# A change to a kernel

A Trainium2 kernel in raw Bass for eight cores. Each change is traced through the code before it is run; then its result is given, and at the end why.

## The inputs

From the reference program:

~~~python
D_MODEL = 1024
BATCH = 8
SEQ = 2048
DEPTH = 2
RET_HEADS = 4
RET_DK = D_MODEL // RET_HEADS
RET_DV = 2 * RET_DK
RET_CHUNK = 128
ROPE_BASE = 10000.0
HGRN_HEADS = 8
HGRN_DK = D_MODEL // HGRN_HEADS
HGRN_DV = D_MODEL // HGRN_HEADS
HGRN_CHUNK = 64
LB_FLOOR = 1e-30
FNET_GROUPS = 4
FNET_WIDTH = D_MODEL
FNET_GROUP_DIM = FNET_WIDTH // FNET_GROUPS
D_FF = 2816
CONV_W = 3
N_BRANCH = 3
EPS = 1e-6
RET_QK_W = RET_HEADS * RET_DK
RET_V_W = RET_HEADS * RET_DV
HGRN_K_W = HGRN_HEADS * HGRN_DK
HGRN_V_W = HGRN_HEADS * HGRN_DV
D_IN = 2 * RET_QK_W + 2 * RET_V_W + 3 * HGRN_K_W + 2 * HGRN_V_W + FNET_WIDTH + N_BRANCH * D_MODEL
def setup_inputs(seed: int = 0) -> dict:
    key = jax.random.key(seed)
    ks = jax.random.split(key, 14)
    f32 = jnp.float32
    def nrm(k, shape, fan_in):
        return jax.random.normal(k, shape, f32) * (fan_in ** -0.5)
    x = jax.random.normal(ks[0], (BATCH, SEQ, D_MODEL), f32)
    positions = jnp.tile(jnp.arange(SEQ, dtype=jnp.int32)[None, :], (BATCH, 1))
    norm_w = 1.0 + 0.05 * jax.random.normal(ks[1], (DEPTH, 4, D_MODEL), f32)
    w_in = nrm(ks[2], (DEPTH, D_MODEL, D_IN), D_MODEL)
    hgrn_lb_logits = jax.random.normal(ks[3], (2, DEPTH, HGRN_K_W), f32)
    hgrn_norm_w = 1.0 + 0.05 * jax.random.normal(ks[4], (DEPTH, HGRN_DV), f32)
    w_ret_o = nrm(ks[5], (DEPTH, RET_V_W, D_MODEL), RET_V_W)
    w_hgrn_o = nrm(ks[6], (DEPTH, HGRN_V_W, D_MODEL), HGRN_V_W)
    w_fnet = nrm(ks[7], (DEPTH, FNET_WIDTH, D_MODEL), FNET_WIDTH)
    w_out = nrm(ks[8], (DEPTH, D_MODEL, D_MODEL), D_MODEL)
    w_up = nrm(ks[9], (DEPTH, D_MODEL, 2 * D_FF), D_MODEL)
    conv_w = nrm(ks[10], (DEPTH, CONV_W, 2 * D_FF), CONV_W)
    conv_b = 0.01 * jax.random.normal(ks[11], (DEPTH, 2 * D_FF), f32)
    w_down = nrm(ks[12], (DEPTH, D_FF, D_MODEL), D_FF)
    return {"x": x, "positions": positions, "norm_w": norm_w, "w_in": w_in,
            "hgrn_lb_logits": hgrn_lb_logits, "hgrn_norm_w": hgrn_norm_w,
            "w_ret_o": w_ret_o, "w_hgrn_o": w_hgrn_o, "w_fnet": w_fnet, "w_out": w_out,
            "w_up": w_up, "conv_w": conv_w, "conv_b": conv_b, "w_down": w_down}
~~~

## The kernel

This version passes the check below. Parts that the changes do not touch are left out, as marked.

~~~python
import contextlib
import numpy as np
import concourse.bass as bass
import concourse.mybir as mybir
from concourse.bass_utils import run_bass_kernel_spmd
F32 = mybir.dt.float32
BF16 = mybir.dt.bfloat16
I32 = mybir.dt.int32
AF = mybir.ActivationFunctionType
ALU = mybir.AluOpType
D = 1024
S = 2048
DEPTH = 2
DFF = 2816
DIN = 15360
NT = 16
NG = 4
EPSV = 1e-6
C_RQ, C_RK, C_RV, C_RG, C_HQ, C_HZF, C_HZB, C_HI, C_HG, C_FU, C_GA = 0, 1024, 2048, 4096, 6144, 7168, 8192, 9216, 10240, 11264, 12288
# ... lines 20 to 26 left out
NPRM = 388
# ... lines 28 to 30 left out
class Steps:
    def __init__(self, sem, known, names):
        self.sem, self.known, self.names, self.n = sem, known, names, 0
    def step(self, *name):
        self.n += 1
        self.names[name] = self.n
        return self.sem, 1
    def here(self, *name):
        self.names[name] = self.n
    def after(self, *name):
        return self.sem, (self.known[name] if self.known else 1)
    def mine(self):
        return self.sem, self.n
class Ring:
    def __init__(self, tiles, sems):
        self.tiles, self.sems, self.k = tiles, sems, 0
    def load(self):
        self.k += 1
        return self.sems[(self.k - 1) % len(self.sems)], 16
    def tile(self, k):
        return self.tiles[k % len(self.tiles)]
    def landed(self, k):
        return self.sems[k % len(self.sems)], 16 * (k // len(self.sems) + 1)
def program(nc, known, names, nlayers):
    dx = nc.dram_tensor("x", [S, D], F32, kind="ExternalInput").ap()
    dpos = nc.dram_tensor("pos", [1, S], I32, kind="ExternalInput").ap()
    dnw = nc.dram_tensor("norm_w", [DEPTH * 4, D], F32, kind="ExternalInput").ap()
    dwin = nc.dram_tensor("w_in", [DEPTH, D, DIN], F32, kind="ExternalInput").ap()
    dwro = nc.dram_tensor("w_ret_o", [DEPTH, 2048, D], F32, kind="ExternalInput").ap()
    dwho = nc.dram_tensor("w_hgrn_o", [DEPTH, D, D], F32, kind="ExternalInput").ap()
    dwfn = nc.dram_tensor("w_fnet", [DEPTH, D, D], F32, kind="ExternalInput").ap()
    dwout = nc.dram_tensor("w_out", [DEPTH, D, D], F32, kind="ExternalInput").ap()
    dwup = nc.dram_tensor("w_up", [DEPTH, D, 2 * DFF], F32, kind="ExternalInput").ap()
    dwdn = nc.dram_tensor("w_down", [DEPTH, DFF, D], F32, kind="ExternalInput").ap()
# ... lines 65 to 71 stand in the diff
    es = contextlib.ExitStack()
    def sem(name):
        return es.enter_context(nc.semaphore(name))
    pe = Steps(sem("pe_done"), known and known["pe"], names["pe"])
    act = Steps(sem("act_done"), known and known["act"], names["act"])
    dve = Steps(sem("dve_done"), known and known["dve"], names["dve"])
    def tile(name, off, shape, dt):
        n = 1
        for d in shape:
            n *= d
        assert off % 4 == 0 and SB0 + off + n * (2 if dt == BF16 else 4) <= SB_END, (name, off, shape)
        t = nc.alloc_sbuf_tensor_at(name, [128, n], dt, offset=SB0 + off)[:]
        if len(shape) > 1:
            ax = " ".join("d%d" % i for i in range(len(shape)))
            t = t.rearrange("p (%s) -> p %s" % (ax, ax), **{"d%d" % i: shape[i] for i in range(len(shape) - 1)})
        return t
    class Map:
        def __init__(self, off):
            self.off = off
        def __call__(self, name, shape, dt):
            n = 2 if dt == BF16 else 4
            for d in shape:
                n *= d
# ... lines 95 to 101 stand in the diff
    def wcols(w, c0, n):
        return w.rearrange("(c p) n -> p c n", p=128)[:, :, c0:c0 + n]
    def rows(d):
        return d.rearrange("(t p) d -> p t d", p=128)
    def four(t):
        return t.rearrange("p (a b) -> p a b", a=4)
    m = Map(0)
    ident = m("ident", [128], BF16)
    onesb = m("onesb", [128], BF16)
    maskf = m("maskf", [128], I32)
    maskb = m("maskb", [128], I32)
    epsb = m("epsb", [1], F32)
    prm = m("prm", [NPRM], F32)
    hp = m("hp", [3, 2, 8], F32)
    cst32 = m("cst32", [512], F32)
    assert m.off <= 6144
    XNT_B = 6144
    MRG_B = XNT_B + 32768
    POOL_B = MRG_B + 65536
    xnT = tile("xnT", XNT_B, [8, S], BF16)
    merged = tile("merged", MRG_B, [8, S], F32)
    m = Map(POOL_B)
    n_nwb = m("n_nwb", [D], F32)
    n_xb = [m("n_xb%d" % i, [D], F32) for i in range(4)]
    n_junk = m("n_junk", [D], F32)
    n_xnb = [m("n_xnb%d" % i, [8, 128], BF16) for i in range(4)]
    n_sc = m("n_sc", [4, 4], F32)
    m = Map(POOL_B)
    r_pi = m("r_pi", [S], I32)
    r_pf = m("r_pf", [S], F32)
    r_u1 = m("r_u1", [S], F32)
    r_cos = m("r_cos", [S], F32)
    r_sin = m("r_sin", [S], F32)
    m = Map(POOL_B)
    r_qT = m("r_qT", [2, S], BF16)
    r_kT = m("r_kT", [2, S], BF16)
# ... lines 138 to 149 left out
    ra = m.off
# ... lines 151 to 154 left out
    r_wro = tile("r_wro", ra + 8192, [4, D], BF16)
    r_wga = Ring([tile("r_wga%d" % i, ra + 2048 * i, [8, 128], BF16) for i in range(4)], [sem("r_wga_in%d" % i) for i in range(4)])
    m = Map(POOL_B)
    h_e0 = m("h_e0", [2, 8], F32)
    h_e1 = m("h_e1", [2, 8], F32)
    h_hoT = m("h_hoT", [8, S], BF16)
    h_q = [m("h_q%d" % d, [S], BF16) for d in range(2)]
    h_k = [m("h_k%d" % d, [S], BF16) for d in range(2)]
    h_V = m("h_V", [NT, 128], BF16)
    h_Sbf = [m("h_Sbf%d" % d, [NT, 128], BF16) for d in range(2)]
    h_gate = m("h_gate", [S], BF16)
# ... lines 166 to 170 left out
    htmp = m.off
    h_q32 = m("h_q32", [512], F32)
    h_sgq = m("h_sgq", [512], F32)
    h_SG = [m("h_SG%d" % d, [512], F32) for d in range(2)]
    h_K = [m("h_K%d" % d, [512], F32) for d in range(2)]
    h_B = [m("h_B%d" % d, [512], F32) for d in range(2)]
    h_D = [m("h_D%d" % d, [512], F32) for d in range(2)]
    h_td = [m("h_td%d" % d, [4], F32) for d in range(2)]
    hend = m.off
    m = Map(htmp)
    h_kTt = [m("h_kTt%d" % d, [NT, 128], BF16) for d in range(2)]
    h_rstd = m("h_rstd", [512], F32)
    h_tq = m("h_tq", [512], F32)
    h_sqb = m("h_sqb", [512], BF16)
# ... lines 185 to 205 stand in the diff
    o_yb = [m("o_yb%d" % i, [D], F32) for i in range(4)]
    o_sc = m("o_sc", [4, 8], F32)
    o_mb = [m("o_mb%d" % i, [8, 128], BF16) for i in range(2)]
    o_w = m("o_w", [8, D], BF16)
    u_actT = tile("u_actT", MRG_B, [22, S], BF16)
    m = Map(MRG_B + 22 * S * 2)
    u_wdn = m("u_wdn", [22, D], BF16)
    uend = m.off
    u_raw = [m("u_raw%d" % i, [S + 2], F32) for i in range(2)]
    u_hc = [m("u_hc%d" % i, [S], F32) for i in range(2)]
    u_w = Ring([m("u_w%d" % i, [8, 128], BF16) for i in range(2)], [sem("u_w_in%d" % i) for i in range(2)])
    m = Map(uend)
    d_nwb = m("d_nwb", [D], F32)
    d_xb = [m("d_xb%d" % i, [D], F32) for i in range(3)]
    d_yb = [m("d_yb%d" % i, [D], F32) for i in range(3)]
    d_sc = m("d_sc", [3, 8], F32)
    cst_in, prm_in = Ring([cst32], [sem("cst_in")]), Ring([prm], [sem("prm_in")])
    nwb_in = Ring([None], [sem("nwb_in")])
# ... lines 224 to 230 stand in the diff
    d_st = Ring(d_yb, [sem("d_st%d" % i) for i in range(3)])
    def x_of(l):
        return rows(dx) if l == 0 else rows(dxs)
    def nk(l, ni):
        return 2 * l + (1 if ni else 0)
    def before_norm(l, ni):
        return ("o", l) if ni else ("u", l - 1)
    def norm_sp(e, l, ni):
        w = before_norm(l, ni)
        if w[1] >= 0:
            e.wait_ge(*dve.after("end", *w))
            ring = o_st if ni else d_st
            for i in range(min(len(ring.sems), ring.k)):
                e.wait_ge(*ring.landed(ring.k - 1 - i))
        e.dma_start(out=n_nwb, in_=dnw[l * 4 + ni:l * 4 + ni + 1, :].partition_broadcast(128)).then_inc(*nwb_in.load())
        src = rows(dxs) if ni else x_of(l)
        for t in range(NT):
            if t >= 4:
                e.wait_ge(*dve.after("xn", l, ni, t - 4))
            e.dma_start(out=n_xb[t % 4], in_=src[:, t, :]).then_inc(*nx_in.load())
    def norm_act(e, l, ni):
# ... lines 252 to 255 left out
        k0 = nk(l, ni) * NT
        def square(t):
            i = t % 4
            e.wait_ge(*act.mine())
            e.activation(out=n_junk, in_=n_xb[i], func=AF.Square, accum_out=n_sc[:, i, 0:1])._wait_ge(*nx_in.landed(k0 + t)).then_inc(*act.step("sq", l, ni, t))
            e.activation(out=n_sc[:, i, 1:2], in_=n_sc[:, i, 0:1], func=AF.Sqrt, scale=1.0 / D, bias=epsb)._wait_ge(*act.mine()).then_inc(*act.step("ms", l, ni, t))
        square(0)
        square(1)
        for t in range(NT):
            if t + 2 < NT:
                square(t + 2)
            e.activation(out=xnT[:, :, t * 128:(t + 1) * 128], in_=psb, func=AF.Copy)._wait_ge(*pe.after("tr", l, ni, t)).then_inc(*act.step("xnT", l, ni, t))
        act.here("end", "n", l, ni)
    def norm_dve(e, l, ni):
        e.wait_ge(*nwb_in.landed(4 * l + (2 if ni else 0)))
# ... lines 271 to 274 left out
        for t in range(NT):
# ... lines 276 to 279 left out
            e.scalar_tensor_tensor(out=n_xnb[i].rearrange("p a b -> p (a b)"), in0=n_xb[i], scalar=n_sc[:, i, 2:3], in1=n_nwb, op0=ALU.mult, op1=ALU.mult)._wait_ge(*dve.mine()).then_inc(*dve.step("xn", l, ni, t))
        dve.here("end", "n", l, ni)
    def norm_pe(e, l, ni):
# ... lines 283 to 286 left out
        for t in range(NT):
            if t >= 1:
                e.wait_ge(*act.after("xnT", l, ni, t - 1))
# ... lines 290 to 295 left out
    def ret_sp(e, l):
        e.wait_ge(*dve.after("end", "n", l, 0))
        e.dma_start(out=r_pi, in_=dpos[0:1, :].partition_broadcast(128)).then_inc(*pos_in.load())
    def ret_pool(e, l):
        e.wait_ge(*dve.after("end", "n", l, 0))
        for h in range(4):
            if h > 0:
                e.wait_ge(*pe.after("g", l, h - 1, 3, 3))
            e.dma_start(out=r_wq, in_=wcols(dwin[l], C_RQ + h * 256, 256)).then_inc(*wqk_in.load())
            e.dma_start(out=r_wk, in_=wcols(dwin[l], C_RK + h * 256, 256)).then_inc(wqk_in.sems[0], 16)
            if h > 0:
                e.wait_ge(*pe.after("y", l, h - 1, 3, 7))
            e.dma_start(out=r_wv, in_=wcols(dwin[l], C_RV + h * 512, 512)).then_inc(*wv_in.load())
            e.dma_start(out=r_mask, in_=dmask[h, :, :]).then_inc(*mask_in.load())
            e.wait_ge(*pe.after("qk", l, h, 1, 3))
            e.dma_start(out=r_wg, in_=wcols(dwin[l], C_RG + h * 512, 512)).then_inc(*wg_in.load())
# ... lines 312 to 318 left out
    def ret_pe(e, l):
        e.wait_ge(*act.after("end", "n", l, 0))
        for h in range(4):
# ... lines 322 to 350 left out
            for g in range(NG):
                gs = slice(g * 512, (g + 1) * 512)
# ... lines 353 to 427 left out
    def ret_dve(e, l):
# ... lines 429 to 432 left out
        e.tensor_tensor(out=r_pf, in0=r_u1, in1=r_pf, op=ALU.subtract)._wait_ge(*dve.mine()).then_inc(*dve.step("ang", l, 0))
        e.tensor_scalar(out=r_u1, in0=r_u1, scalar1=0.25, scalar2=None, op0=ALU.add)._wait_ge(*dve.mine()).then_inc(*dve.step("u2", l))
        e.wait_ge(*dve.mine())
        e.tensor_scalar(out=r_pf, in0=r_u1, scalar1=MAGIC, scalar2=MAGIC, op0=ALU.add, op1=ALU.subtract)._wait_ge(*act.after("sin", l)).then_inc(*dve.step("rnd2", l))
        e.tensor_tensor(out=r_pf, in0=r_u1, in1=r_pf, op=ALU.subtract)._wait_ge(*dve.mine()).then_inc(*dve.step("ang", l, 1))
        e.wait_ge(*act.after("cos", l))
        for h in range(4):
            if h > 0:
                e.wait_ge(*pe.after("sc", l, h - 1, 3, 15))
            for i in range(2):
                dst = (r_qT, r_kT)[i]
                for g in range(NG):
                    gs = slice(g * 512, (g + 1) * 512)
# ... lines 446 to 456 left out
            for g in range(NG):
                gs = slice(g * 512, (g + 1) * 512)
                for j in range(NT):
                    off = 1920 - 128 * j + 512 * g
# ... lines 461 to 472 left out
        for c in range(8):
            for g in range(NG):
                gs = slice(g * 512, (g + 1) * 512)
# ... lines 476 to 508 left out
    def hgrn_pe(e, l):
        e.wait_ge(*act.after("end", "r", l))
        e.wait_ge(*dve.after("end", "r", l))
        for h in range(8):
# ... lines 513 to 550 left out
            def scores(c):
                c0 = c * 128
                ab = bank4(6 + c % 2)
# ... lines 554 to 559 left out
            for c in range(NT):
                g = c // 4
                cs = slice(c * 128, (c + 1) * 128)
# ... lines 563 to 566 left out
                ob = bank4(g % 2)[:, c % 4, :]
# ... lines 568 to 586 left out
        for c in range(8):
# ... lines 588 to 590 left out
            for g in range(NG):
                gs = slice(g * 512, (g + 1) * 512)
# ... lines 593 to 601 left out
    def hgrn_act(e, l):
# ... lines 603 to 608 left out
        for h in range(8):
            for g in range(NG):
                gs = slice(g * 512, (g + 1) * 512)
# ... lines 612 to 654 left out
        for c in range(8):
            for g in range(NG):
# ... lines 657 to 659 left out
                e.activation(out=h_sgt, in_=ps[2 + g % 2], func=AF.Sigmoid)._wait_ge(*pe.after("hga", l, c, g)).then_inc(*act.step("hsga", l, c, g))
        act.here("end", "h", l)
    def hgrn_dve(e, l):
# ... lines 663 to 667 left out
        else:
            e.tensor_tensor(out=h_e0, in0=h_e0, in1=h_e1, op=ALU.add)._wait_ge(*act.after("e1", l)).then_inc(*dve.step("esum", l))
            e.reciprocal(out=h_e0, in_=h_e0)._wait_ge(*dve.mine()).then_inc(*dve.step("erec", l))
            e.tensor_tensor(out=hp[:, 0, :, :], in0=h_e1, in1=h_e0, op=ALU.mult)._wait_ge(*dve.mine()).then_inc(*dve.step("lb", l))
        e.tensor_scalar(out=hp[:, 1, :, :], in0=hp[:, 0, :, :], scalar1=-1.0, scalar2=1.0, op0=ALU.mult, op1=ALU.add)._wait_ge(*dve.mine()).then_inc(*dve.step("lb1", l))
        e.tensor_scalar(out=hp[:, 2, :, :], in0=hp[:, 1, :, :], scalar1=-1.0, scalar2=None, op0=ALU.mult)._wait_ge(*dve.mine()).then_inc(*dve.step("hp", l))
# ... lines 674 to 680 left out
        for h in range(8):
            if h > 0:
                e.wait_ge(*pe.after("o", l, h - 1, NT - 1))
            for g in range(NG):
                gs = slice(g * 512, (g + 1) * 512)
                bb = (g % 2) * 4
                e.wait_ge(*dve.mine())
                e.tensor_tensor(out=h_q32, in0=ps[bb], in1=h_sgq, op=ALU.mult)._wait_ge(*act.after("s3", l, h, g)).then_inc(*dve.step("hq32", l, h, g))
                e.tensor_tensor(out=h_gate[:, gs], in0=ps[bb + 3], in1=h_D[0], op=ALU.mult).then_inc(*dve.step("hgate", l, h, g))
                for d in range(2):
                    e.tensor_scalar(out=h_K[d], in0=h_SG[d], scalar1=hp[:, 2, d, h:h + 1], scalar2=hp[:, 1, d, h:h + 1], op0=ALU.mult, op1=ALU.add).then_inc(*dve.step("hK", l, h, g, d))
                for d in range(2):
                    e.tensor_tensor_scan(out=h_B[d], data0=h_rmk, data1=h_SG[d], initial=0.0, op0=ALU.mult, op1=ALU.add)._wait_ge(*act.after("lnf", l, h, g, d)).then_inc(*dve.step("hB", l, h, g, d))
                e.wait_ge(*dve.mine())
                for d in range(2):
                    if g > 0:
                        e.wait_ge(*act.after("E2", l, h, g - 1, d))
                    e.tensor_tensor(out=h_td[d], in0=four(h_B[d])[:, :, 127], in1=four(h_B[d])[:, :, 63], op=ALU.subtract).then_inc(*dve.step("htd", l, h, g, d))
                e.tensor_tensor(out=four(h_D[0]), in0=four(h_B[0]), in1=four(h_B[0])[:, :, 63:64].broadcast_to([128, 4, 128]), op=ALU.subtract).then_inc(*dve.step("hD", l, h, g, 0))
                e.tensor_tensor(out=h_D[1], in0=h_SG[1], in1=h_B[1], op=ALU.subtract).then_inc(*dve.step("hD1", l, h, g))
                e.wait_ge(*dve.mine())
                e.tensor_tensor(out=four(h_B[1]), in0=four(h_D[1]), in1=four(h_D[1])[:, :, 64:65].broadcast_to([128, 4, 128]), op=ALU.subtract)._wait_ge(*act.after("E1", l, h, g, 1)).then_inc(*dve.step("hD", l, h, g, 1))
                for d in range(2):
                    e.scalar_tensor_tensor(out=h_q[d][:, gs], in0=h_q32, scalar=HSCALE, in1=h_SG[d], op0=ALU.mult, op1=ALU.mult)._wait_ge(*act.after("ep", l, h, g, d)).then_inc(*dve.step("hq", l, h, g, d))
                for d in range(2):
                    e.tensor_tensor(out=h_k[d][:, gs], in0=h_K[d], in1=h_SG[d], op=ALU.mult)._wait_ge(*act.after("em", l, h, g, d)).then_inc(*dve.step("hk", l, h, g, d))
            for g in range(NG):
                e.tensor_copy(out=h_V[:, g * 4:(g + 1) * 4, :], in_=bank4(g))._wait_ge(*pe.after("hv", l, h, g)).then_inc(*dve.step("hV", l, h, g))
            if h > 0:
                e.wait_ge(*act.after("S", l, h - 1, NT - 1, 1))
# ... lines 711 to 713 left out
            for n in range(NT):
                for d in range(2):
                    c = n if d == 0 else NT - 1 - n
                    e.wait_ge(*dve.after("hS", l, h, n - 1, d) if n > 0 else dve.mine())
                    e.scalar_tensor_tensor(out=h_St[d], in0=h_St[d], scalar=h_Esc[d][:, 0, c:c + 1], in1=h_ut[d], op0=ALU.mult, op1=ALU.add)._wait_ge(*act.after("ut", l, h, n, d)).then_inc(*dve.step("hS", l, h, n, d))
            for c in range(NT):
# ... lines 720 to 723 left out
                    e.copy_predicated(out=h_AT[(c % 2) * 2 + d], mask=(maskf, maskb)[d], data=bank4(6 + c % 2)[:, d, :])._wait_ge(*pe.after("a", l, h, c)).then_inc(*dve.step("at", l, h, c, d))
                if c % 4 == 3:
                    g = c // 4
                    gs = slice(g * 512, (g + 1) * 512)
                    e.wait_ge(*dve.mine())
                    e.tensor_tensor(out=h_tq, in0=ps[g % 2], in1=h_rstd, op=ALU.mult)._wait_ge(*act.after("hrstd", l, h, g)).then_inc(*dve.step("htq", l, h, g))
                    e.scalar_tensor_tensor(out=h_hoT[:, h, gs], in0=h_tq, scalar=prm[:, P_HNW + l:P_HNW + l + 1], in1=h_gate[:, gs], op0=ALU.mult, op1=ALU.mult)._wait_ge(*dve.mine()).then_inc(*dve.step("ho", l, h, g))
        for c in range(8):
            for g in range(NG):
                gs = slice(g * 512, (g + 1) * 512)
                e.wait_ge(*dve.mine())
# ... lines 735 to 883 stand in the diff
        e.dma_start(out=o_nwb, in_=dnw[l * 4 + 1:l * 4 + 2, :].partition_broadcast(128)).then_inc(*nwb_in.load())
        for t in range(NT):
            i = t % 4
            if t >= 4:
                e.wait_ge(*dve.after("o_res", l, t - 4))
            e.dma_start(out=o_xb[i], in_=x_of(l)[:, t, :]).then_inc(*ox_in.load())
            if t >= 2:
                e.wait_ge(*dve.after("o_res", l, t - 2))
                e.dma_start(out=rows(dxs)[:, t - 2, :], in_=o_yb[(t - 2) % 4]).then_inc(*o_st.load())
        for t in (NT - 2, NT - 1):
            e.wait_ge(*dve.after("o_res", l, t))
            e.dma_start(out=rows(dxs)[:, t, :], in_=o_yb[t % 4]).then_inc(*o_st.load())
    def mix_pool(e, l):
        e.wait_ge(*dve.after("end", "f", l))
        e.dma_start(out=o_w, in_=dwout[l].rearrange("(c p) n -> p c n", p=128)).then_inc(*wout_in.load())
    def mix_pe(e, l):
        e.wait_ge(*dve.after("end", "f", l))
        e.wait_ge(*wout_in.landed(l))
# ... lines 902 to 909 left out
        pe.here("end", "o", l)
    def mix_act(e, l):
        e.wait_ge(*dve.after("end", "f", l))
        def narrow(t):
            if t >= 2:
                e.wait_ge(*pe.after("wo", l, t - 2))
            e.activation(out=o_mb[t % 2], in_=merged[:, :, t * 128:(t + 1) * 128], func=AF.Copy).then_inc(*act.step("mb", l, t))
        narrow(0)
        for t in range(NT):
# ... lines 919 to 921 left out
            if t >= 4:
                e.wait_ge(*o_st.landed(NT * l + t - 4))
# ... lines 924 to 926 left out
            e.activation(out=o_sc[:, i, 3:4], in_=o_sc[:, i, 2:3], func=AF.Sqrt, scale=1.0 / D, bias=epsb)._wait_ge(*dve.after("o_ss", l, t)).then_inc(*act.step("o_ms", l, t))
        act.here("end", "o", l)
    def mix_dve(e, l):
        e.wait_ge(*nwb_in.landed(4 * l + 1))
        for t in range(NT):
# ... lines 932 to 934 left out
            e.tensor_tensor(out=o_sc[:, i, 2:3], in0=o_sc[:, i, 0:1], in1=o_sc[:, i, 1:2], op=ALU.add)._wait_ge(*act.after("o_q1", l, t)).then_inc(*dve.step("o_ss", l, t))
            e.reciprocal(out=o_sc[:, i, 4:5], in_=o_sc[:, i, 3:4])._wait_ge(*act.after("o_ms", l, t)).then_inc(*dve.step("o_rs", l, t))
            e.wait_ge(*dve.mine())
            for hh in range(2):
                hs = slice(hh * 512, (hh + 1) * 512)
                e.scalar_tensor_tensor(out=o_yb[i][:, hs], in0=ps[(t % 2) * 2 + hh], scalar=o_sc[:, i, 4:5], in1=o_nwb[:, hs], op0=ALU.mult, op1=ALU.mult).then_inc(*dve.step("o_n%d" % hh, l, t))
            e.wait_ge(*dve.mine())
            e.tensor_tensor(out=o_yb[i], in0=o_yb[i], in1=o_xb[i], op=ALU.add)._wait_ge(*ox_in.landed(NT * l + t)).then_inc(*dve.step("o_res", l, t))
        dve.here("end", "o", l)
    def ffn_pool(e, l):
        e.wait_ge(*act.after("end", "n", l, 2))
        e.wait_ge(*dve.after("end", "n", l, 2))
        for f in range(22):
            for i in range(2):
                if f >= 1:
                    e.wait_ge(*pe.after("up", l, f - 1, i, 3))
                e.dma_start(out=u_w.tile(i), in_=wcols(dwup[l], i * DFF + f * 128, 128)).then_inc(*u_w.load())
            if f == 0:
                e.dma_start(out=u_wdn, in_=dwdn[l].rearrange("(f p) n -> p f n", p=128)).then_inc(*wdn_in.load())
    def ffn_pe(e, l):
        e.wait_ge(*act.after("end", "n", l, 2))
        for f in range(22):
            for i in range(2):
                e.wait_ge(*u_w.landed(44 * l + 2 * f + i))
# ... lines 959 to 975 left out
    def ffn_act(e, l):
        e.wait_ge(*dve.after("pad", l))
        for f in range(22):
            for i in range(2):
# ... lines 980 to 984 left out
                for g in range(NG):
                    gs = slice(g * 512, (g + 1) * 512)
# ... lines 987 to 1028 left out
    def ffn_sp(e, l):
# ... lines 1030 to 1039 left out
        for t in (NT - 2, NT - 1):
            e.wait_ge(*dve.after("d_res", l, t))
            e.dma_start(out=dst[:, t, :], in_=d_yb[t % 3]).then_inc(*d_st.load())
    block = es.enter_context(nc.Block())
    @block.sync
    def _(e):
        e.dma_start(out=cst32, in_=dcst[:, :]).then_inc(*cst_in.load())
        e.dma_start(out=prm, in_=dprm[:, :]).then_inc(*prm_in.load())
# ... lines 1048 to 1053 left out
        for i in range(3):
            e.wait_ge(*d_st.landed(d_st.k - 1 - i))
# ... lines 1056 to 1075 left out
    def _(e):
        e.wait_ge(*dve.after("consts"))
        e.wait_ge(*prm_in.landed(0))
# ... lines 1079 to 1087 left out
    def _(e):
        e.wait_ge(*cst_in.landed(0))
        for i, t in enumerate((ident, onesb, maskf, maskb)):
            e.tensor_copy(out=t, in_=cst32[:, i * 128:(i + 1) * 128]).then_inc(*dve.step("const"))
        e.memset(epsb, EPSV).then_inc(*dve.step("consts"))
        e.wait_ge(*prm_in.landed(0))
# ... lines 1094 to 1101 left out
    es.close()
# ... lines 1103 to 1109 left out
    return nc
def _constants():
    cst = np.zeros((128, 512), np.float32)
    cst[:, 0:128] = np.eye(128, dtype=np.float32)
    cst[:, 128:256] = 1.0
    s_ = np.arange(128)[:, None]; t_ = np.arange(128)[None, :]
    cst[:, 256:384] = (s_ <= t_).astype(np.float32)
    cst[:, 384:512] = (s_ >= t_).astype(np.float32)
    gam = 1.0 - 2.0 ** (-5.0 - np.arange(4, dtype=np.float64))
    m_ = np.arange(128)[:, None]; c_ = np.arange(3968)[None, :]
    rmask = np.stack([(256.0 ** -0.5) * g ** np.abs(c_ - 1920 - m_) for g in gam]).astype(np.float32)
# ... lines 1121 to 1131 stand in the diff
    if "nc" not in _CACHE:
# ... lines 1133 to 1139 stand in the diff
    prm[:, P_HNW:P_HNW + 2] = np.asarray(hgrn_norm_w, f32).T
    prm[:, P_CW:P_CW + 264] = np.asarray(conv_w, f32).reshape(DEPTH, 3, 44, 128).transpose(3, 0, 1, 2).reshape(128, 264)
    prm[:, P_CB:P_CB + 88] = np.asarray(conv_b, f32).reshape(DEPTH, 44, 128).transpose(2, 0, 1).reshape(128, 88)
    prm[:, P_IF] = (10000.0 ** (-np.arange(128, dtype=np.float32) / np.float32(128))).astype(f32)
# ... lines 1144 to 1150 stand in the diff
    res = run_bass_kernel_spmd(nc, in_maps, core_ids=list(range(8)))
    return np.stack([np.asarray(r["out"], f32) for r in res.results], axis=0)
~~~

## The check

Each version is built for the chip and then run in the instruction-level simulator with its race detector on. The run must end, and the outputs must be finite and agree with the reference within bounds. A version can fail by a data race, a semaphore race, a deadlock, NaN or inf, wrong values, a read of memory that it has not written, or a refusal by the build. The simulator fills memory that was never written with NaN and refuses most reads of bytes that still belong to an earlier tile.

## Change 1, to the kernel above

~~~diff
--- before.py
+++ after.py
@@ -65,7 +65,8 @@
     dprm = nc.dram_tensor("prm", [128, NPRM], F32, kind="ExternalInput").ap()
     dmask = nc.dram_tensor("rmask", [4, 128, 3968], F32, kind="ExternalInput").ap()
     dcg = nc.dram_tensor("cg", [2, 256, 256], F32, kind="ExternalInput").ap()
-    ddft = nc.dram_tensor("dft", [2, S, S], F32, kind="ExternalInput").ap()
+    ddft = nc.dram_tensor("dft", [4, 512, 512], F32, kind="ExternalInput").ap()
+    dfrow = nc.dram_tensor("frow", [128, 520], F32, kind="ExternalInput").ap()
     dcst = nc.dram_tensor("cst", [128, 512], F32, kind="ExternalInput").ap()
     dout = nc.dram_tensor("out", [S, D], F32, kind="ExternalOutput").ap()
     dxs = nc.dram_tensor("xs", [S, D], F32, kind="Internal").ap()
@@ -95,7 +96,8 @@
             t = tile(name, self.off, shape, dt)
             self.off += (n + 63) // 64 * 64
             return t
-    ps = [es.enter_context(nc.psum_tensor("ps%d" % b, [128, 512], F32))[:] for b in range(8)]
+    pt = es.enter_context(nc.psum_tensor("pt", [128, 4096], F32))[:]
+    ps = [pt[:, b * 512:(b + 1) * 512] for b in range(8)]
     def bank4(b):
         return ps[b].rearrange("p (a n) -> p a n", a=4)
     psb = ps[7].bitcast(BF16).rearrange("p (a b) -> p a b", a=8)
@@ -185,21 +187,26 @@
     h_sgt = tile("h_sgt", htmp, [512], F32)
     h_w = Ring([tile("h_w%d" % i, max(hend, m.off) + 2048 * i, [8, 128], BF16) for i in range(8)], [sem("h_w_in%d" % i) for i in range(8)])
     m = Map(POOL_B)
-    f_A = m("f_A", [NT, D], BF16)
-    f_B = m("f_B", [NT, D], BF16)
-    fend = m.off
-    f_Zc = m("f_Zc", [8, 256], BF16)
-    f_Zs = m("f_Zs", [8, 256], BF16)
-    f_fu = [m("f_fu%d" % i, [2, 256], BF16) for i in range(2)]
-    f_cg = m("f_cg", [2, 256], BF16)
-    f_sg = m("f_sg", [2, 256], BF16)
-    f_wfn = m("f_wfn", [8, D], BF16)
-    f_wfu = Ring([m("f_wfu%d" % i, [8, 256], BF16) for i in range(2)], [sem("f_wfu_in%d" % i) for i in range(2)])
-    m = Map(fend)
-    f_y = m("f_y", [8, 512], F32)
-    f_sgt = m("f_sgt", [512], F32)
-    f_tab = Ring([m("f_tab%d" % i, [512], BF16) for i in range(12)], [sem("f_tab_in%d" % i) for i in range(12)])
-    f_wga = Ring([m("f_wga%d" % i, [8, 128], BF16) for i in range(4)], [sem("f_wga_in%d" % i) for i in range(4)])
+    f_Z = [m("f_Z%d" % q, [4, D], BF16) for q in range(4)]
+    f_Zr = m("f_Zr", [D], BF16)
+    f_tab = [m("f_tab%d" % q, [4, 512], BF16) for q in range(4)]
+    f_row = m("f_row", [520], BF16)
+    f_cg = m("f_cg", [2, 2, 256], BF16)
+    fa = m.off
+    f_fold = [[m("f_fold%d_%d" % (i, q), [512], BF16) for q in range(4)] for i in range(4)]
+    f_mid = m("f_mid", [8], BF16)
+    fb = m.off
+    f_ehi = [m("f_ehi%d" % i, [2052], F32) for i in range(2)]
+    f_o = m("f_o", [1028], F32)
+    f_wfu = Ring([m("f_wfu%d" % i, [8, 128], BF16) for i in range(6)], [sem("f_wfu_in%d" % i) for i in range(6)])
+    m = Map(fb)
+    f_y = m("f_y", [8, S], BF16)
+    f_qt = m("f_qt", [1024], F32)
+    f_wfn = tile("f_wfn", fa, [8, D], BF16)
+    m = Map(POOL_B)
+    f_wga = Ring([m("f_wga%d" % i, [8, 128], BF16) for i in range(8)], [sem("f_wga_in%d" % i) for i in range(8)])
+    f_sg = [m("f_sg%d" % i, [512], F32) for i in range(2)]
+    f_tq = [m("f_tq%d" % i, [512], F32) for i in range(2)]
     m = Map(POOL_B)
     o_nwb = m("o_nwb", [D], F32)
     o_xb = [m("o_xb%d" % i, [D], F32) for i in range(4)]
@@ -224,7 +231,7 @@
     nx_in = Ring(n_xb, [sem("nx_in%d" % i) for i in range(4)])
     pos_in = Ring([r_pi], [sem("pos_in")])
     wqk_in, wv_in, mask_in, wg_in, wro_in = (Ring([None], [sem(n)]) for n in ("wqk_in", "wv_in", "mask_in", "wg_in", "wro_in"))
-    cg_in, wfn_in, wout_in, wdn_in = (Ring([None], [sem(n)]) for n in ("cg_in", "wfn_in", "wout_in", "wdn_in"))
+    cg_in, ftab_in, wfn_in, wout_in, wdn_in = (Ring([None], [sem(n)]) for n in ("cg_in", "ftab_in", "wfn_in", "wout_in", "wdn_in"))
     ox_in = Ring(o_xb, [sem("ox_in%d" % i) for i in range(4)])
     o_st = Ring(o_yb, [sem("o_st%d" % i) for i in range(4)])
     dx_in = Ring(d_xb, [sem("dx_in%d" % i) for i in range(3)])
@@ -735,149 +742,175 @@
                 e.tensor_tensor(out=h_tq, in0=ps[g % 2], in1=h_sgt, op=ALU.mult)._wait_ge(*act.after("hsga", l, c, g)).then_inc(*dve.step("htq2", l, c, g))
                 e.tensor_tensor(out=merged[:, c, gs], in0=merged[:, c, gs], in1=h_tq, op=ALU.add)._wait_ge(*dve.mine()).then_inc(*dve.step("hy", l, c, g))
         dve.here("end", "h", l)
-    units = [(tg, G) for tg in range(8) for G in range(4)]
     def fft_pool(e, l):
         e.wait_ge(*dve.after("end", "h", l))
-        e.dma_start(out=f_cg, in_=dcg[0].rearrange("(c p) n -> p c n", p=128)).then_inc(*cg_in.load())
-        e.dma_start(out=f_sg, in_=dcg[1].rearrange("(c p) n -> p c n", p=128)).then_inc(cg_in.sems[0], 16)
+        for ct in range(8):
+            if ct == 1:
+                e.dma_start(out=f_cg, in_=dcg.rearrange("z (c p) n -> p z c n", p=128)).then_inc(*cg_in.load())
+            if ct >= 6:
+                e.wait_ge(*pe.after("fu", l, ct - 6))
+            e.dma_start(out=f_wfu.tile(8 * l + ct), in_=wcols(dwin[l], C_FU + ct * 128, 128)).then_inc(*f_wfu.load())
+        for q in range(4):
+            e.dma_start(out=f_tab[q], in_=ddft[q].rearrange("(t p) m -> p t m", p=128)).then_inc(ftab_in.sems[0], 16)
+        e.dma_start(out=f_row, in_=dfrow[:, :]).then_inc(*ftab_in.load())
+        e.wait_ge(*pe.after("fzr", l))
         e.dma_start(out=f_wfn, in_=dwfn[l].rearrange("(c p) n -> p c n", p=128)).then_inc(*wfn_in.load())
-        for i, (tg, G) in enumerate(units):
-            if i >= 2:
-                e.wait_ge(*pe.after("fu", l, i - 2))
-            e.dma_start(out=f_wfu.tile(i), in_=wcols(dwin[l], C_FU + G * 256, 256)).then_inc(*f_wfu.load())
-        e.wait_ge(*pe.after("ab", l, 7, 1, 1, 1))
-        n, kw = 0, 0
-        for kg in range(NG):
-            for i in range(NT):
-                for s in range(2):
-                    if n >= 12:
-                        e.wait_ge(*pe.after("dft", l, n - 12))
-                    e.dma_start(out=f_tab.tile(128 * l + n), in_=ddft[s, i * 128:(i + 1) * 128, kg * 512:(kg + 1) * 512]).then_inc(*f_tab.load())
-                    n += 1
-            for c in range(8):
-                if kw >= 4:
-                    e.wait_ge(*pe.after("fga", l, (kw - 4) // 8, (kw - 4) % 8))
-                e.dma_start(out=f_wga.tile(32 * l + kw), in_=wcols(dwin[l], C_GA + 2048 + c * 128, 128)).then_inc(*f_wga.load())
-                kw += 1
+        e.wait_ge(*pe.after("fp", l, 7))
+        for c in range(8):
+            e.dma_start(out=f_wga.tile(8 * l + c), in_=wcols(dwin[l], C_GA + 2048 + c * 128, 128)).then_inc(*f_wga.load())
     def fft_pe(e, l):
         e.wait_ge(*dve.after("end", "h", l))
-        def fu(i):
-            tg, G = units[i]
-            e.wait_ge(*f_wfu.landed(32 * l + i))
-            if i >= 2:
-                e.wait_ge(*act.after("fu", l, i - 2))
+        def fu(ct):
+            e.wait_ge(*f_wfu.landed(8 * l + ct))
+            for b in (2, 3, 0, 1):
+                if ct > 0 and b == 2:
+                    e.wait_ge(*act.after("fhi", l, ct - 1))
+                elif ct > 0 and b == 0:
+                    e.wait_ge(*dve.after("fo", l, ct - 1))
+                for k in range(8):
+                    r = e.matmul(ps[b], lhsT=f_wfu.tile(8 * l + ct)[:, k, :], rhs=xnT[:, k, b * 512:(b + 1) * 512], start=k == 0, stop=k == 7)
+                if b == 3:
+                    r.then_inc(*pe.step("fuh", l, ct))
+                elif b == 1:
+                    r.then_inc(*pe.step("fu", l, ct))
+        def fz(G):
+            if G == 0:
+                e.wait_ge(cg_in.sems[0], 16 * (l + 1))
+            for q in range(4):
+                if q >= 2 or G > 0:
+                    e.wait_ge(*(act.after("fz", l, G, q - 2) if q >= 2 else act.after("fz", l, G - 1, q + 2)))
+                e.wait_ge(*dve.after("fold", l, 2 * G + 1, q))
+                for j in range(4):
+                    ob = pt[:, (4 + 2 * (q % 2)) * 512 + j * 256:(4 + 2 * (q % 2)) * 512 + (j + 1) * 256]
+                    for cc in range(2):
+                        r = e.matmul(ob, lhsT=f_fold[(2 * G + cc) % 4][q][:, j * 128:(j + 1) * 128], rhs=f_cg[:, q // 2, cc, :], start=cc == 0, stop=cc == 1)
+                r.then_inc(*pe.step("fz", l, G, q))
+        for ct in range(8):
+            fu(ct)
+            if ct in (2, 4, 6):
+                fz(ct // 2 - 1)
+        e.wait_ge(*dve.after("fmid", l, 7))
+        e.wait_ge(*dve.after("fo", l, 7))
+        for G in range(4):
             for cc in range(2):
+                r = e.matmul(pt[0:1, G * 256:(G + 1) * 256], lhsT=f_mid[:, 2 * G + cc:2 * G + cc + 1], rhs=f_cg[:, 0, cc, :], start=cc == 0, stop=cc == 1)
+        r.then_inc(*pe.step("fzr", l))
+        fz(3)
+        e.wait_ge(ftab_in.sems[0], 80 * (l + 1))
+        e.wait_ge(*act.after("fzr", l))
+        for c in range(8):
+            cs = slice(c * 128, (c + 1) * 128)
+            b0 = 4 * (c % 2)
+            if c >= 2:
+                e.wait_ge(*dve.after("fy", l, c - 2))
+            else:
+                e.wait_ge(*act.after("fz", l, 3, 3))
+            for q, b in ((3, 2), (2, 3), (0, 0), (1, 1)):
+                for j in range(4):
+                    r = e.matmul(ps[b0 + b], lhsT=f_Z[q][:, j, cs], rhs=f_tab[q][:, j, :], start=j == 0, stop=j == 3 and q in (1, 2))
+                if q == 3:
+                    for j in range(4):
+                        e.matmul(ps[b0 + b][:, 0:1], lhsT=f_Z[0][:, j, cs], rhs=f_row[:, 512 + j:513 + j], start=False, stop=False)
+                    r = e.matmul(ps[b0 + b][:, 0:1], lhsT=f_Zr[0:1, cs], rhs=f_row[0:1, 516:517], start=False, stop=True)
+                elif q == 0:
+                    r = e.matmul(ps[b0 + b], lhsT=f_Zr[0:1, cs], rhs=f_row[0:1, 0:512], start=False, stop=True)
+                if q == 2:
+                    r.then_inc(*pe.step("fq", l, c))
+            r.then_inc(*pe.step("fp", l, c))
+        e.wait_ge(*wfn_in.landed(l))
+        e.wait_ge(*dve.after("fy", l, 7))
+        for c in range(8):
+            e.wait_ge(*f_wga.landed(8 * l + c))
+            for g in range(NG):
+                gs = slice(g * 512, (g + 1) * 512)
+                b0 = 2 * (g % 4)
+                n = c * NG + g
+                if n >= 4:
+                    e.wait_ge(*dve.after("ft", l, c - 1, g))
                 for k in range(8):
-                    r = e.matmul(ps[(i % 2) * 2 + cc][:, 0:256], lhsT=f_wfu.tile(i)[:, k, cc * 128:(cc + 1) * 128], rhs=xnT[:, k, tg * 256:(tg + 1) * 256], start=k == 0, stop=k == 7)
-            r.then_inc(*pe.step("fu", l, i))
-        fu(0)
-        e.wait_ge(cg_in.sems[0], 32 * (l + 1))
-        for i, (tg, G) in enumerate(units):
-            if i + 1 < len(units):
-                fu(i + 1)
-            e.wait_ge(*act.after("fu", l, i))
-            if G == 0 and tg > 0:
-                e.wait_ge(*act.after("ab", l, tg - 1, 1, 1, 0))
-                e.wait_ge(*dve.after("ab", l, tg - 1, 1, 1, 1))
-            elif G > 0:
-                e.wait_ge(*dve.after("zz", l, i - 1, 1, 1))
-            for z in range(2):
-                for c2 in range(2):
-                    for cc in range(2):
-                        r = e.matmul(ps[4 + 2 * z + c2][:, 0:256], lhsT=(f_cg, f_sg)[z][:, cc, c2 * 128:(c2 + 1) * 128], rhs=f_fu[i % 2][:, cc, :], start=cc == 0, stop=cc == 1)
-                    r.then_inc(*pe.step("zz", l, i, z, c2))
-            if G == 3:
-                e.wait_ge(*dve.after("zz", l, i, 1, 1))
-                if tg == 0:
-                    e.wait_ge(*wfn_in.landed(l))
-                n = 0
-                for t2 in range(2):
-                    for z in range(2):
-                        for half in range(2):
-                            if n >= 4:
-                                e.wait_ge(*(act if half == 0 else dve).after("ab", l, tg, t2 - 1, z, half))
-                            for c in range(8):
-                                r = e.matmul(ps[4 + n % 4], lhsT=(f_Zc, f_Zs)[z][:, c, t2 * 128:(t2 + 1) * 128], rhs=f_wfn[:, c, half * 512:(half + 1) * 512], start=c == 0, stop=c == 7)
-                            r.then_inc(*pe.step("ab", l, tg, t2, z, half))
-                            n += 1
-        e.wait_ge(*act.after("ab", l, 7, 1, 1, 0))
-        e.wait_ge(*dve.after("ab", l, 7, 1, 1, 1))
-        n, kw = 0, 0
-        for kg in range(NG):
-            ks = slice(kg * 512, (kg + 1) * 512)
-            for i in range(NT):
-                for s in range(2):
-                    e.wait_ge(*f_tab.landed(128 * l + n + s))
-                for c in range(8):
-                    if i == 0 and kg > 0:
-                        if c < 2:
-                            e.wait_ge(*act.after("fsg", l, kg - 1, 6 + c))
-                        else:
-                            e.wait_ge(*act.after("fy", l, kg - 1, c))
-                    e.matmul(ps[c], lhsT=f_A[:, i, c * 128:(c + 1) * 128], rhs=f_tab.tile(128 * l + n), start=i == 0, stop=False)
-                    r = e.matmul(ps[c], lhsT=f_B[:, i, c * 128:(c + 1) * 128], rhs=f_tab.tile(128 * l + n + 1), start=False, stop=i == NT - 1)
-                r.then_inc(*pe.step("dft", l, n))
-                pe.here("dft", l, n + 1)
-                n += 2
-            for c in range(8):
-                e.wait_ge(*f_wga.landed(32 * l + kw))
-                if c < 2:
-                    e.wait_ge(*act.after("fy", l, kg, 1))
-                else:
-                    e.wait_ge(*act.after("fsg", l, kg, c - 2))
+                    r = e.matmul(ps[b0], lhsT=f_wga.tile(8 * l + c)[:, k, :], rhs=xnT[:, k, gs], start=k == 0, stop=k == 7)
+                r.then_inc(*pe.step("fga", l, c, g))
                 for k in range(8):
-                    r = e.matmul(ps[c % 2], lhsT=f_wga.tile(32 * l + kw)[:, k, :], rhs=xnT[:, k, ks], start=k == 0, stop=k == 7)
-                r.then_inc(*pe.step("fga", l, kg, c))
-                kw += 1
+                    r = e.matmul(ps[b0 + 1], lhsT=f_wfn[:, k, c * 128:(c + 1) * 128], rhs=f_y[:, k, gs], start=k == 0, stop=k == 7)
+                r.then_inc(*pe.step("fw", l, c, g))
         pe.here("end", "f", l)
     def fft_act(e, l):
         e.wait_ge(*pe.after("end", "h", l))
-        e.wait_ge(*dve.after("end", "h", l))
-        def fu(i):
-            if i >= 2:
-                e.wait_ge(*pe.after("zz", l, i - 2, 1, 1))
-            for cc in range(2):
-                r = e.activation(out=f_fu[i % 2][:, cc, :], in_=ps[(i % 2) * 2 + cc][:, 0:256], func=AF.Copy)._wait_ge(*pe.after("fu", l, i)).then_inc(*act.step("fu", l, i))
-        fu(0)
-        for i, (tg, G) in enumerate(units):
-            if i + 1 < len(units):
-                fu(i + 1)
-            if G == 3:
-                n = 0
-                for t2 in range(2):
-                    for z in range(2):
-                        e.activation(out=(f_A, f_B)[z][:, tg * 2 + t2, 0:512], in_=ps[4 + n % 4], func=AF.Copy)._wait_ge(*pe.after("ab", l, tg, t2, z, 0)).then_inc(*act.step("ab", l, tg, t2, z, 0))
-                        n += 2
-        for kg in range(NG):
-            if kg > 0:
-                e.wait_ge(*dve.after("fm", l, kg - 1, 7))
-            for c in range(8):
-                e.activation(out=f_y[:, c, :], in_=ps[c], func=AF.Copy)._wait_ge(*pe.after("dft", l, (kg * NT + NT - 1) * 2)).then_inc(*act.step("fy", l, kg, c))
-            for c in range(8):
-                if c > 0:
-                    e.wait_ge(*dve.after("fmul", l, kg, c - 1))
-                e.activation(out=f_sgt, in_=ps[c % 2], func=AF.Sigmoid)._wait_ge(*pe.after("fga", l, kg, c)).then_inc(*act.step("fsg", l, kg, c))
+        e.wait_ge(*dve.after("fpad", l))
+        def fz(G):
+            for q in range(4):
+                zb = (4 + 2 * (q % 2)) * 512
+                e.activation(out=f_Z[q][:, :, G * 256:(G + 1) * 256], in_=pt[:, zb:zb + 1024].rearrange("p (a b) -> p a b", a=4), func=AF.Copy)._wait_ge(*pe.after("fz", l, G, q)).then_inc(*act.step("fz", l, G, q))
+        for ct in range(8):
+            if ct >= 2:
+                e.wait_ge(*dve.after("fold", l, ct - 2, 3))
+                e.wait_ge(*dve.after("fmid", l, ct - 2))
+            e.activation(out=f_ehi[ct % 2][:, 1024:2048], in_=pt[:, 1024:2048], func=AF.Copy)._wait_ge(*pe.after("fuh", l, ct)).then_inc(*act.step("fhi", l, ct))
+            if ct in (2, 4, 6):
+                fz(ct // 2 - 1)
+        e.activation(out=f_Zr[0:1, :], in_=pt[0:1, 0:1024], func=AF.Copy)._wait_ge(*pe.after("fzr", l)).then_inc(*act.step("fzr", l))
+        fz(3)
+        for c in range(8):
+            b0 = 4 * (c % 2)
+            if c == 0:
+                e.wait_ge(*dve.after("fold", l, 7, 3))
+                e.wait_ge(*dve.after("fmid", l, 7))
+                e.wait_ge(*pe.after("fu", l, 7))
+            else:
+                e.wait_ge(*dve.after("fy", l, c - 1))
+            e.activation(out=f_qt, in_=pt[:, (b0 + 2) * 512:(b0 + 4) * 512], func=AF.Copy)._wait_ge(*pe.after("fq", l, c)).then_inc(*act.step("fq", l, c))
+            e.activation(out=f_y[:, c, 1024:1025], in_=ps[b0 + 2][:, 0:1], func=AF.Copy).then_inc(*act.step("fy1", l, c))
+            e.activation(out=f_y[:, c, 0:1], in_=ps[b0][:, 0:1], func=AF.Copy)._wait_ge(*pe.after("fp", l, c)).then_inc(*act.step("fy0", l, c))
+        for c in range(8):
+            for g in range(NG):
+                n = c * NG + g
+                if n >= 2:
+                    e.wait_ge(*dve.after("ft", l, (n - 2) // 4, (n - 2) % 4))
+                elif n == 0:
+                    e.wait_ge(*pe.after("fp", l, 7))
+                e.activation(out=f_sg[n % 2], in_=ps[2 * (g % 4)], func=AF.Sigmoid)._wait_ge(*pe.after("fga", l, c, g)).then_inc(*act.step("fsg", l, c, g))
         act.here("end", "f", l)
     def fft_dve(e, l):
         e.wait_ge(*pe.after("end", "h", l))
+        e.wait_ge(*act.after("end", "h", l))
         e.wait_ge(*dve.after("end", "h", l))
-        for i, (tg, G) in enumerate(units):
-            if G == 0 and tg > 0:
-                e.wait_ge(*pe.after("ab", l, tg - 1, 1, 1, 1))
-            for z in range(2):
-                for c2 in range(2):
-                    e.tensor_copy(out=(f_Zc, f_Zs)[z][:, G * 2 + c2, :], in_=ps[4 + 2 * z + c2][:, 0:256])._wait_ge(*pe.after("zz", l, i, z, c2)).then_inc(*dve.step("zz", l, i, z, c2))
-            if G == 3:
-                n = 1
-                for t2 in range(2):
-                    for z in range(2):
-                        e.tensor_copy(out=(f_A, f_B)[z][:, tg * 2 + t2, 512:1024], in_=ps[4 + n % 4])._wait_ge(*pe.after("ab", l, tg, t2, z, 1)).then_inc(*dve.step("ab", l, tg, t2, z, 1))
-                        n += 2
-        for kg in range(NG):
-            ks = slice(kg * 512, (kg + 1) * 512)
-            for c in range(8):
-                e.tensor_tensor(out=f_y[:, c, :], in0=f_y[:, c, :], in1=f_sgt, op=ALU.mult)._wait_ge(*act.after("fsg", l, kg, c)).then_inc(*dve.step("fmul", l, kg, c))
-                e.tensor_tensor(out=merged[:, c, ks], in0=merged[:, c, ks], in1=f_y[:, c, :], op=ALU.add)._wait_ge(*dve.mine()).then_inc(*dve.step("fm", l, kg, c))
+        for i in range(2):
+            e.memset(f_ehi[i][:, 2048:2049], 0.0).then_inc(*dve.step("fpad", l))
+        e.memset(f_o[:, 1024:1025], 0.0).then_inc(*dve.step("fpad", l))
+        e.wait_ge(*dve.mine())
+        for ct in range(8):
+            x = f_ehi[ct % 2]
+            fold = f_fold[ct % 4]
+            e.wait_ge(*act.after("fhi", l, ct))
+            if ct > 0:
+                e.wait_ge(*dve.mine())
+            e.tensor_tensor(out=x[:, 0:1024], in0=pt[:, 0:1024], in1=x[:, 2048:1024:-1], op=ALU.add)._wait_ge(*pe.after("fu", l, ct)).then_inc(*dve.step("fe", l, ct))
+            e.tensor_tensor(out=f_o[:, 0:1024], in0=pt[:, 0:1024], in1=x[:, 2048:1024:-1], op=ALU.subtract).then_inc(*dve.step("fo", l, ct))
+            if ct >= 4:
+                e.wait_ge(*pe.after("fz", l, ct // 2 - 2, 3))
+            e.wait_ge(*dve.mine())
+            e.tensor_tensor(out=fold[0], in0=x[:, 0:512], in1=x[:, 1024:512:-1], op=ALU.add).then_inc(*dve.step("fold", l, ct, 0))
+            e.tensor_tensor(out=fold[1], in0=x[:, 0:512], in1=x[:, 1024:512:-1], op=ALU.subtract).then_inc(*dve.step("fold", l, ct, 1))
+            e.tensor_tensor(out=fold[2], in0=f_o[:, 1:513], in1=f_o[:, 1023:511:-1], op=ALU.add).then_inc(*dve.step("fold", l, ct, 2))
+            e.tensor_tensor(out=fold[3], in0=f_o[:, 0:512], in1=f_o[:, 1024:512:-1], op=ALU.subtract).then_inc(*dve.step("fold", l, ct, 3))
+            e.tensor_copy(out=f_mid[:, ct:ct + 1], in_=x[:, 512:513]).then_inc(*dve.step("fmid", l, ct))
+        for c in range(8):
+            b0 = 4 * (c % 2)
+            y = f_y[:, c, :]
+            e.wait_ge(*act.after("fy0", l, c))
+            e.tensor_tensor(out=y[:, 2:1024:2], in0=ps[b0][:, 1:512], in1=f_qt[:, 1:512], op=ALU.subtract).then_inc(*dve.step("fy_", l, c, 0))
+            e.tensor_tensor(out=y[:, 2046:1024:-2], in0=ps[b0][:, 1:512], in1=f_qt[:, 1:512], op=ALU.add).then_inc(*dve.step("fy_", l, c, 1))
+            e.tensor_tensor(out=y[:, 1:1024:2], in0=ps[b0 + 1], in1=f_qt[:, 512:1024], op=ALU.subtract).then_inc(*dve.step("fy_", l, c, 2))
+            e.tensor_tensor(out=y[:, 2047:1024:-2], in0=ps[b0 + 1], in1=f_qt[:, 512:1024], op=ALU.add).then_inc(*dve.step("fy", l, c))
+        for c in range(8):
+            for g in range(NG):
+                gs = slice(g * 512, (g + 1) * 512)
+                n = c * NG + g
+                if n >= 2:
+                    e.wait_ge(*dve.after("fm", l, (n - 2) // 4, (n - 2) % 4))
+                e.wait_ge(*act.after("fsg", l, c, g))
+                e.tensor_tensor(out=f_tq[n % 2], in0=ps[2 * (g % 4) + 1], in1=f_sg[n % 2], op=ALU.mult)._wait_ge(*pe.after("fw", l, c, g)).then_inc(*dve.step("ft", l, c, g))
+                e.tensor_tensor(out=merged[:, c, gs], in0=merged[:, c, gs], in1=f_tq[n % 2], op=ALU.add)._wait_ge(*dve.mine()).then_inc(*dve.step("fm", l, c, g))
         dve.here("end", "f", l)
     def mix_sp(e, l):
         e.wait_ge(*dve.after("end", "f", l))
@@ -1121,11 +1154,19 @@
     i_ = np.arange(256, dtype=np.float64)
     ang = 2 * np.pi * np.outer(i_, i_) / 256.0
     cg = np.stack([np.cos(ang), np.sin(ang)]).astype(np.float32) / 16.0
-    n_ = np.arange(S, dtype=np.int64)
-    nk = (np.outer(n_, n_) % S).astype(np.float64)
-    ang = 2 * np.pi * nk / S
-    dft = np.stack([np.cos(ang), -np.sin(ang)]).astype(np.float32) / np.float32(np.sqrt(S))
-    return cst, rmask, cg, dft
+    n_ = np.arange(512, dtype=np.float64)[:, None]
+    m_ = np.arange(512, dtype=np.float64)[None, :]
+    w = np.pi / 1024.0
+    dft = np.stack([np.cos(w * n_ * 2 * m_), np.cos(w * n_ * (2 * m_ + 1)), np.sin(w * (n_ + 1) * (2 * m_ + 1)), np.sin(w * n_ * 2 * m_)])
+    dft[2, 511, :] *= 0.5
+    dft[3, 0, :] = 0.0
+    frow = np.zeros((128, 520))
+    frow[0, 0:512] = np.cos(np.pi * m_[0])
+    frow[:, 512:516] = np.cos(np.pi * n_).reshape(4, 128).T
+    frow[0, 516] = 1.0
+    dft = (dft / np.sqrt(S)).astype(np.float32)
+    frow = (frow / np.sqrt(S)).astype(np.float32)
+    return cst, rmask, cg, dft, frow
 _CACHE = {}
 def kernel(x, positions, norm_w, w_in, hgrn_lb_logits, hgrn_norm_w, w_ret_o, w_hgrn_o, w_fnet, w_out,
            w_up, conv_w, conv_b, w_down):
@@ -1133,7 +1174,7 @@
         _CACHE["nc"] = build_program()
         _CACHE["const"] = _constants()
     nc = _CACHE["nc"]
-    cst, rmask, cg, dft = _CACHE["const"]
+    cst, rmask, cg, dft, frow = _CACHE["const"]
     f32 = np.float32
     prm = np.zeros((128, NPRM), f32)
     prm[:, P_LBL:P_LBL + 32] = np.asarray(hgrn_lb_logits, f32).reshape(2, DEPTH, 8, 128).transpose(3, 0, 1, 2).reshape(128, 32)
@@ -1144,7 +1185,7 @@
     shared = dict(norm_w=np.ascontiguousarray(np.asarray(norm_w, f32).reshape(DEPTH * 4, D)),
                   w_in=np.asarray(w_in, f32), w_ret_o=np.asarray(w_ret_o, f32), w_hgrn_o=np.asarray(w_hgrn_o, f32),
                   w_fnet=np.asarray(w_fnet, f32), w_out=np.asarray(w_out, f32), w_up=np.asarray(w_up, f32),
-                  w_down=np.asarray(w_down, f32), prm=prm, rmask=rmask, cg=cg, dft=dft, cst=cst)
+                  w_down=np.asarray(w_down, f32), prm=prm, rmask=rmask, cg=cg, dft=dft, frow=frow, cst=cst)
     xs = np.asarray(x, f32)
     pos = np.asarray(positions, np.int32)
     in_maps = [dict(shared, x=np.ascontiguousarray(xs[b]), pos=np.ascontiguousarray(pos[b:b + 1])) for b in range(8)]
~~~

### Trace

1. Hunks in order.
- `ddft` shrinks to [4,512,512]; `dfrow` [128,520] is new.
- PSUM becomes one tensor `pt` [128,4096], with `ps[b]` as slices of it.
- The f_ map is rebuilt: `f_Z`, `f_Zr`, `f_tab`, `f_row`, `f_cg`, `f_fold`, `f_mid`, `f_ehi`, `f_o`, `f_wfu`; then `f_y`, `f_qt` from `fb`, `f_wfn` from `fa`, and `f_wga`, `f_sg`, `f_tq` from POOL_B.
- Semaphore `ftab_in` is added.
- The four fft functions are rewritten.
- The host constants change, and `frow` is passed on.

2. Space, in bytes from POOL_B. `f_Z` is 4×8192=32768; `f_Zr` 2048 gives 34816; `f_tab` 4×4096 gives 51200; `f_row` 1040 rounds to 1088, 52288; `f_cg` 2048 gives fa=54336. `f_fold` 16×1024 gives 70720; `f_mid` 64 gives fb=70784. `f_ehi` 2052×4=8208→8256, twice, 87296; `f_o` 4112→4160, 91456; `f_wfu` 6×2048, 103744. The second map: `f_y` 32768 to 103552, `f_qt` 4096 to 107648. With POOL_B=104448 the end is 212096, which is 207.1 KiB; against about 208 KiB that leaves about 700 bytes if SB0 adds nothing and SB_END-SB0 is about that figure. SB0 and SB_END are left out. The old map: 65536+4096+4096+2048+1024+1024+16384+8192=102400. u_ map: MRG_B+90112+45056 = 135168, uend; raw 8200→8256 ×2, hc 16384, w 4096: 135168+16512+16384+4096=172160 from MRG_B=38912, ending at 211072. So passing code reaches at least 211072 and the new one 212096, 1024 more than that. The Trainium skill's SBUF page gives about 208 KiB as usable, so it fits if SB0 to SB_END is about that span. The hgrn map's end cannot be formed. Unseen constants leave a small doubt.

3. `f_wfn` at fa: 16384 bytes, 54336..70720, exactly the fold tiles. Its load waits on `pe.after("fzr", l)`. But `fz(3)` is issued after "fzr" on the tensor queue and reads `f_fold[(2*3+cc)%4]` = fold[2], fold[3]. fold[2] starts at fa+8192, inside `f_wfn`. Is the load then ordered behind fz(3)? `fft_pool` issues `wfn` after `pe.after("fzr")` only. In `fft_pe` the code order is: fz in the loop at ct 2,4,6 for G=0,1,2; then fmid and fo waits; the row matmuls with `.then_inc(*pe.step("fzr", l))`; then `fz(3)` with its q=0..3 groups. The waits inside `fz(3)` are on `act.after("fz", l, 2, q+2)` and the fold steps; nothing there holds the Pool queue.

4. Does anything else hold the load? Pool's previous waits are `pe.after("fu", l, ct-6)` up to ct=7, "fu" 1. The wait on "fzr" is the last before the DMA. The wait value is the tensor counter at the step "fzr", lower than that of ("fz", l, 3, 0..3). The DMA's own latency is about 2 µs by the Trainium skill's DMA page, while fz(3) is 4 groups × 8 matmuls of N=256, about 32 × 0.1 µs, with two activation waits between q=1 and q=2. Timing is not order in any case: no semaphore orders the write of fold[2], fold[3] bytes behind the reads by fz(3).

5. Are the bytes truly overlapping? `f_fold[i][q]` is allocated in order i, then q, 1024 bytes each, so fold[2] is fa+8192..fa+12288 and fold[3] fa+12288..fa+16384. `f_wfn` [8,1024] bf16 covers fa..fa+16384. Partitions are all 128 for both. Then the DMA write meets matmul reads at the same addresses. Also the DVE writes fold[2], fold[3] for ct=6,7: fold 7 q=0..3 writes. "fzr" waits on `dve.after("fmid", l, 7)`, issued after the folds of 7. The fold writes carry increments, and the step count reaching "fmid" 7 means all of them are counted, so the writes are closed. The reads are not.

6. Correction check: could step names put "fzr" after fz(3)? `pe.step` increments in trace order, and `r.then_inc(*pe.step("fzr", l))` is textually before `fz(3)`. The activation order matches: "fzr" copy, then `fz(3)`. So the number is smaller. The finding stands.

7. `fu` banks: PE writes 2,3,0,1. For ct>0 bank 2 waits on "fhi" ct-1, bank 0 on "fo" ct-1. `fo` follows `fe`, both readers of banks 0,1. Closed. The first fu takes banks 2,3 after `dve.after("end","h")`.

8. `fz` banks: q even uses 4,5, odd uses 6,7. Waits: q≥2 on act fz q-2; G>0 q<2 on act fz G-1, q+2. Each 256-column group runs start/stop before the next in the same bank, so the bits cleared cause no lost sums. Closed.

9. fu wait cycles: PE at ct=2 runs fz(0) after fu(2), needing fold 1. ACT at ct=2 does fhi 2, needing fold 0, then fz(0). DVE fold 4 waits on pe fz(0) q=3. fu(3) needs fhi 2, issued before fz(0) on ACT. No cycle.

10. "fzr": banks 0,1 row 0, waits on "fo" 7. The four [1,256] groups are in sequence. ACT copies `pt[0:1,0:1024]`. The c=0 products, all after `act.after("fzr")`, write banks 2,3 first, then 0,1. c=1 uses 4..7 after fz 3,3. Closed.

11. The q=3 accumulation: four matmuls on bank b0+2, start at j=0, none stopped; single-column ones add where bits are set. `f_row[:,512+j]` gives the Nyquist sum and `f_Zr` its mid term. `f_tab[3]` column 0 is sin 0, so column 0 is clean. K=1 operands sit on partition 0. Closed.

12. Folds: `x[:, 2048:1024:-1]` takes 2048 down to 1025, 1024 elements; index 2048 is the zero pad, so e[0]=x0. `x[:,1024:512:-1]` at index 1024 is the raw x[1024], folded with e[0]; fold[0] j=0 is e0+x1024. f_mid is e[512]. fold[2] n+1: o[1..512] with o[1023..512], and 511 halved. Signs: cos − sin part for the lower half, as y = P − Q, matches −sin times sin. Only one PSUM input per operation. `fe` writes x[0:1024] while reading x above 1024: disjoint.

13. `f_y` and `f_qt` over f_ehi, f_o, f_wfu: `f_qt` copy waits fold 7, fmid 7 and pe "fu" 7. `f_y` likewise follows. `f_wga` over `f_Z` waits pe "fp" 7; `f_sg`, `f_tq` at 16384..24576 lie in f_Z, ACT waits fp 7. Closed. `ftab_in` counts 5×16=80 per layer, `cg_in` 16. Closed.

14. The final gate: bank reuse at n≥4 waits "ft" c-1,g; ft follows fsg. Banks 2g, 2g+1 across engines are disjoint. "fp" c+2 waits "fy" c. ACT's fy0 reads b0 before DVE, which waits fy0. Closed.

15. Weighing: the riskiest and unclosed place is `f_wfn` written over fold[2] and fold[3] while `fz(3)` may still read them, ordered only by "fzr". It holds on every schedule as an unordered pair, in the first layer. If the write lands early the values go wrong too, but the race detector meets the unordered pair first. The space margin of step 2 is a lesser doubt. The forecast is a data race between the `f_wfn` load and the matmuls of `fz(3)`.

Verdict before the run: it fails with a data race (chance of passing: 5 in 100).

### Result

The version failed with a data race.

~~~text
RaceCondition: Single-core race (core 0)
WRITE(f_wfn_180) without proper synchronization with prior op READ(f_fold2_0_160) which is PE instruction #8521, but this WRITE is only synchronized with PE instructions through #8520. The current op is SDMA packets on SWDGE queue 0 (qPoolDynamic) engines 0,1,2,3,4,5,6,7,8,9,10,11,12,13,14,15 (#102 on engine 0).
Prior Instruction I-11285 :  PE Matmult out=[dt.float32@pt_set+2048:[[4096, 128], [1, 256]]] in=[dt.bfloat16@f_cg_151_set:[[1024, 128], [1, 256]], dt.bfloat16@f_fold2_0_160_set:[[512, 128], [1, 128]]] start_tensor_calc=True stop_tensor_calc=False tile_size=(128, 128) tile_position=(0, 0) 
Current Instruction I-791 :  PL DMACopy out=[dt.bfloat16@f_wfn_180_set:[[8192, 128], [1024, 8], [1, 1024]]] in=[dt.float32@w_fnet_set:[[1024, 128], [131072, 8], [1, 1024]]] queue=qPoolDynamic mode=Copy oob_is_err=True cce_op=AluOpType.bypass single_packet=False ant_dge_precooked=False  update:S[wfn_in]+=16
  Fi
~~~

## Trying a fix

Steps 3 to 5 found this. Prior op PE #8521 is the first matmul of `fz(3)`, reading `f_fold2_0_160`; the load of `f_wfn_180` is ordered only through #8520, the last "fzr" matmul. The repair must wait for `("fz", l, 3, 3)`, the last fold read.

~~~diff
--- before.py
+++ after.py
@@ -754,5 +754,5 @@
             e.dma_start(out=f_tab[q], in_=ddft[q].rearrange("(t p) m -> p t m", p=128)).then_inc(ftab_in.sems[0], 16)
         e.dma_start(out=f_row, in_=dfrow[:, :]).then_inc(*ftab_in.load())
-        e.wait_ge(*pe.after("fzr", l))
+        e.wait_ge(*pe.after("fz", l, 3, 3))
         e.dma_start(out=f_wfn, in_=dwfn[l].rearrange("(c p) n -> p c n", p=128)).then_inc(*wfn_in.load())
         e.wait_ge(*pe.after("fp", l, 7))
~~~

The increment of ("fz", l, 3, 3) follows every matmul that reads the fold tiles, and those matmuls wait for the fold writes. `fz(3)` needs neither `f_wfn` nor `f_wga`, so the later Pool wait closes no cycle. Sizes and DMA counts stay. The remaining risk is the product and gate phases, which the stopped run may not have reached; their bank, tile and index orders recount clean, so a pass is likely. Chance of passing: 86 in 100.

The patched version passed the check.

The run confirms that waiting on ("fz", l, 3, 3) removes the race and hides no second fault that the check sees; the patched version was not run on a chip. The patch cures the fault and keeps the change whole, giving up only the overlap of the `f_wfn` load with `fz(3)`.

## Why change 1 failed

A DMA may overwrite a tile's bytes only when its write is ordered after the completion of every earlier read of them. The rule shows in the detector's message and in the code, where "fzr" precedes `fz(3)`. One increment suffices because, as the Trainium skill's TensorE page says, matmuls start and end in program order. Before the change `f_wfn` lay clear of the tiles then in use, so the wait for ("end", "h", l) sufficed.

A chip could be harmed: the DMA page says the DMA engines do not wait on semaphores, so any wait happens on the issuing sequencer before dispatch, and nothing else holds this write back while `fz(3)` waits for ScalarE copies. Corruption there is possible; it was not run on a chip.

The trace in hindsight. The forecast was right, by the reported cause. Steps 3 to 6 decided it.

Step 4 is false in "two activation waits between q=1 and q=2": there is one, `act.after("fz", l, 3, 0)`, besides a DVE fold wait. Step 3 is false in "The waits inside `fz(3)` are on `act.after("fz", l, 2, q+2)` and the fold steps": that form serves q=0 and 1; q=2 and 3 wait on `act.after("fz", l, 3, q - 2)`. Step 2 is false where it ends the old map at 102400: that is only its first branch, and the second one, from `fend`, adds 38912 to 65536 and ends at 104448, still below the end of the u_ map. None of these touches the finding.

Recounted, 212096 bytes and 80 per layer hold. Step 2's space doubt rested on left-out constants; the patched version's pass settles it. That pass also meets no fault in the places steps 7 to 14 closed.

To carry over. When a change lays a load's buffer over earlier tiles, list every reader of each overlapped slot, and check that the load's waits name each reading engine's last reader, or a step ordered after it, not an earlier milestone.
